# A change to a kernel

A Trainium2 kernel in raw Bass. Each change is traced through the code before it is run; then its result is given, and at the end why.

## The inputs

From the reference program:

~~~python
D_MODEL = 2048
BATCH = 1
SEQ = 256
DEPTH = 1
D_HGRN = D_MODEL // 2
HGRN_HEAD_DIM = 128
HGRN_HEADS = D_HGRN // HGRN_HEAD_DIM
D_CONV = D_MODEL - D_HGRN
D_MIX = D_HGRN + D_CONV
CONV_WIDTH = 3
CHUNK = 64
D_FF = -(-8 * D_MODEL // (3 * 256)) * 256
EPS = 1e-6
SPLIT_SIZES = (D_HGRN, D_HGRN, D_HGRN, D_HGRN, D_HGRN, D_CONV, D_CONV, D_CONV)
D_IN_PROJ = sum(SPLIT_SIZES)
SPLIT_OFFSETS = [int(o) for o in np.cumsum(SPLIT_SIZES)[:-1]]
N_HEADS_MLA = 8
Q_LORA_RANK = 512
KV_LORA_RANK = 512
QK_NOPE_DIM = 128
QK_ROPE_DIM = 64
QK_HEAD_DIM = QK_NOPE_DIM + QK_ROPE_DIM
V_HEAD_DIM = 128
MLA_WIDTH = N_HEADS_MLA * V_HEAD_DIM
N_HEADS_SB = 8
SB_HEAD_DIM = 128
SB_WIDTH = N_HEADS_SB * SB_HEAD_DIM
D_FF_2 = -(-8 * D_MODEL // (3 * 256)) * 256
D_IN = Q_LORA_RANK + KV_LORA_RANK + QK_ROPE_DIM + 3 * SB_WIDTH + 2 * D_MODEL
Q_BLOCK = 128
ROPE_THETA = 10000.0
_drawn_inputs = setup_inputs
def setup_inputs(seed=0):
    out = dict(first_inputs(seed))
    for name, value in second_inputs(seed + 1).items():
        if name != "x":
            out[name + "_2"] = value
    return out
def setup_inputs(seed=0):
    import zlib
    import numpy as np
    out = dict(_drawn_inputs(seed))
    spreads = {}
    factors = {'hgrn_norm_w': 6.934,
     'ffn_norm_w': 4.356,
     'final_norm_w': 2.677,
     'g_norm1_2': 7.138,
     'g_norm2_2': 4.209,
     'g_q_latent_2': 8.0,
     'g_kv_latent_2': 8.0,
     'g_q_head_2': 8.0,
     'g_k_head_2': 8.0}
    for name, (base, spread) in spreads.items():
        noise = np.random.default_rng([zlib.crc32(name.encode()), seed]).standard_normal(out[name].shape)
        drawn = base * np.exp(spread * noise) if base else spread * noise
        out[name] = __import__('jax').numpy.asarray(drawn.astype(out[name].dtype))
    for name, factor in factors.items():
        out[name] = (out[name] * factor).astype(out[name].dtype)
    return out
~~~

## The kernel

This version passes the check below. Parts that the changes do not touch are left out, as marked.

~~~python
from contextlib import ExitStack
import numpy as np
import concourse.bass as bass
from concourse import mybir
F32 = mybir.dt.float32
F32R = mybir.dt.float32r
U8 = mybir.dt.uint8
ALU = mybir.AluOpType
ACT = mybir.ActivationFunctionType
AX_X = mybir.AxisListType.X
ds = bass.ds
P = 128
S = 256
TT = S // P
D = 2048
KT = D // P
NB = 512
# ... lines 18 to 21 left out
DH = 1024
HEADS = DH // P
FF = 5632
FKT = FF // P
GH_HEADS = 2
GROUPS = HEADS // GH_HEADS
GW = GH_HEADS * P
LEVELS = 7
# ... lines 30 to 36 left out
def level_matrices():
    r = np.arange(P)[:, None]
    t = np.arange(P)[None, :]
    fwd, bwd, masks = [], [], []
# ... lines 41 to 51 left out
def shape_constants():
    r = np.arange(P)[:, None]
    t = np.arange(P)[None, :]
    levels, masks = level_matrices()
    before = (r < t).astype(np.float32)
# ... lines 57 to 74 left out
    def done(self, ins):
        ins.then_inc(self.sem, 1)
        self.n += 1
        self.eng.wait_ge(self.sem, self.n + self.shift)
# ... lines 79 to 83 left out
def build_program(nc, a, out):
    V, A, T = nc.vector, nc.scalar, nc.tensor
    with ExitStack() as ctx:
        def sb(name, shape, dt=F32, stack=ctx):
            return stack.enter_context(nc.sbuf_tensor(name, shape, dt))
        def sem(name):
            return ctx.enter_context(nc.semaphore(name))
# ... lines 91 to 96 left out
        with ExitStack() as use:
            h_e = sb("h_e", [P, 2, 2, 4 * P], stack=use)
            h_kd = sb("h_kd", [P, 2, 4 * P], stack=use)
# ... lines 100 to 105 left out
        masks = sb("masks", [P, 8 * P], U8)
# ... lines 107 to 113 left out
        small = sb("small", [P, 6, 32])
        mod = sb("mod", [P, KT])
        ident = plain[:, 0:P]
        after = plain[:, P:2 * P]
# ... lines 118 to 160 left out
        with ExitStack() as use:
# ... lines 162 to 164 left out
            h_k = sb("h_k", [P, TT, 2, GW], stack=use)
            h_q = sb("h_q", [P, TT, GW], stack=use)
            g_lo = sb("g_lo", [P, TT, 2, GW], F32R, stack=use)
            h_qT = sb("h_qT", [P, 4 * P], stack=use)
            h_kT = sb("h_kT", [P, 2, 4 * P], stack=use)
            h_a = sb("h_a", [P, 4 * P], stack=use)
            h_c = sb("h_c", [P, 4 * P], stack=use)
            h_o = sb("h_o", [P, 4 * P], stack=use)
            h_sq = sb("h_sq", [P, 4 * P], stack=use)
# ... lines 174 to 214 left out
        with ExitStack() as use:
            acc = use.enter_context(nc.psum_tensor("acc", [P, 2, TT, NB], F32))
            tp = use.enter_context(nc.psum_tensor("tp", [P, 2, NB], F32))
            aux = use.enter_context(nc.psum_tensor("aux", [P, 2, NB], F32))
# ... lines 219 to 231 left out
        ada_used, ada_summed, ada_col, ada_kept = sem("ada_used"), sem("ada_summed"), sem("ada_col"), sem("ada_kept")
# ... lines 233 to 258 left out
        def sp_chunk(sp, c, i, per, src, n=NB):
# ... lines 260 to 294 left out
        def sp_pairs(sp, name, n, src, also=None):
# ... lines 296 to 331 left out
        def norm_squares_only(act, n, t, src=None, into=None):
            A.activation((xn if into is None else into)[:, t], (x if src is None else src)[:, t], ACT.Square, accum_out=small[:, 0, t:t + 1]).then_inc(sq_done, 1)
            act.wait_ge(sq_done, TT * n + t + 1)
        def norm_root(act, n):
            act.wait_ge(var_ready, n + 1)
            A.activation(small[:, 3, 0:TT], small[:, 2, 0:TT], ACT.Sqrt).then_inc(root_ready, 1)
        def root_step(dve, cd, ss, v, r, y, tmp, width, ready, rooted, value):
            cd.done(V.tensor_scalar(v, ss, 1.0 / width, EPS, ALU.mult, ALU.add))
# ... lines 340 to 343 left out
            cd.done(V.tensor_scalar(tmp, tmp, -0.5, 1.5, ALU.mult, ALU.add))
            cd.done(V.tensor_tensor(y, y, tmp, ALU.mult))
        def norm_steps(dve, cd, n):
            dve.wait_ge(sq_done, TT * (n + 1))
            root_step(dve, cd, *(small[:, j, 0:TT] for j in (0, 1, 2, 3, 4)), D, var_ready, root_ready, n + 1)
# ... lines 349 to 352 left out
        def root_table(act):
            A.activation(small[:, 4, 31:32], cols[:, 0:1], ACT.Sqrt)
        def act_norm_root(act, n, w):
            act.wait_ge(var_ready, n)
            A.activation(small[:, 3, 0:w], small[:, 2, 0:w], ACT.Sqrt).then_inc(root_ready, 1)
        def dve_norm_root(dve, cd, n, w):
            v, r, y, tmp = (small[:, j, 0:w] for j in (1, 2, 3, 4))
# ... lines 360 to 363 left out
            cd.done(V.scalar_tensor_tensor(out=y, in0=tmp, scalar=1.5, in1=y, op0=ALU.add, op1=ALU.mult))
# ... lines 365 to 367 left out
        def dve_norm_spread(dve, src, js):
            for j in js:
                c = slice(SPREAD[j], SPREAD[j + 1])
                for t in range(TT):
                    V.tensor_scalar(xn[:, t, c], src[:, t, c], small[:, 3, t:t + 1], None, ALU.mult).then_inc(norm_scaled, 1)
# ... lines 373 to 380 left out
        def pe_operand(pe, g0, n, src, only=None):
            for g in range(n) if only is None else only:
# ... lines 383 to 385 left out
                for kk in range(CK):
                    for t in range(TT):
                        col = (CK * g + kk) * P
                        ins = T.transpose(tp[:, G % 2, kk * S + t * P:kk * S + (t + 1) * P],
                                          src[:, t, col:col + P], ident)
                ins.then_inc(tp_ready, 1)
        def act_operand(act, g0, n, scale, bias=None, only=None):
            for g in range(n) if only is None else only:
# ... lines 394 to 397 left out
                for kk in range(CK):
                    m = CK * g + kk
                    A.activation(stage[:, G % 2, kk], tp[:, G % 2, kk * S:(kk + 1) * S], ACT.Identity,
# ... lines 401 to 407 left out
        def dve_operand(dve, cd, g0, n, kt0, only=None):
# ... lines 409 to 422 left out
        def pe_normed(pe, op, n):
            def operand(g):
# ... lines 425 to 427 left out
                for kk in range(CK):
                    for t in range(TT):
                        c = (CK * g + kk) * P
                        dst = tp[:, G % 2, kk * S + t * P:kk * S + (t + 1) * P]
                        ins = T.transpose(dst, xn[:, t, c:c + P], ident)
# ... lines 433 to 457 left out
        def dve_ada(dve, cd, n, i, k, ring):
# ... lines 459 to 462 left out
            for kk in range(CK):
# ... lines 464 to 466 left out
                else:
                    ins = V.scalar_tensor_tensor(out=ada_acc[:], in0=ring[:, j, kk], scalar=cact[:, m:m + 1],
                                                 in1=ada_acc[:], op0=ALU.mult, op1=ALU.add)
# ... lines 470 to 474 left out
            if k == 7:
                if n in ADA_PLAIN and not later(i):
                    dve.sem_inc(ada_folded)
                else:
                    dve.wait_ge(ada_kept, i + n) if n or later(i) else None
                    cd.done(V.transpose(aux[:, 1], ada_acc[:]))
                    V.tensor_reduce(ada_part[:], aux[:, 1].rearrange("p (b t) -> p b t", t=32), AX_X, ALU.add).then_inc(ada_folded, 1)
        def pe_ada(pe, n, i):
            pe.wait_ge(ada_folded, i + n + 1)
            if n or later(i):
                pe.wait_ge(ada_kept, i + n)
            if n in ADA_PLAIN and not later(i):
                for f in range(4):
                    mm = T.matmul(aux[:, 1, f:f + 1], ada_acc[:, f * P:(f + 1) * P], ones[:, 0:1], start=True, stop=True)
            else:
                mm = T.matmul(aux[:, 1, 0:16], quarters, ada_part[:], start=True, stop=True)
            mm.then_inc(ada_col, 1)
        def dve_ada_keep(dve, n, i):
            dve.wait_ge(ada_col, i + n + 1)
            c = ds(i * 4 + 4 * n, 4)
            if n in ADA_PLAIN and not later(i):
                V.tensor_tensor(ada[:, c], aux[:, 1, 0:4], bada[:, c], ALU.add).then_inc(ada_kept, 1)
            else:
                sums = aux[:, 1, 0:16].rearrange("p (c r) -> p r c", r=4)
                for r in range(4):
                    q = slice(32 * r, 32 * r + 32)
                    ins = V.tensor_tensor(ada[q, c], sums[q, r], bada[q, c], ALU.add)
                ins.then_inc(ada_kept, 1)
        def dve_ada_at(dve, cd, n, ring, before=True):
# ... lines 504 to 509 left out
        def pe_ada_at(pe, n, before=True):
# ... lines 511 to 517 left out
        IN1 = ((DH, ACT.Copy), (2 * DH, ACT.Copy), (0, ACT.Silu), (3 * DH, ACT.Copy))
        REC = (((4 * DH, ACT.Silu), (DH + NB, ACT.Copy), (2 * DH + NB, ACT.Copy)),
               ((NB, ACT.Silu), (3 * DH + NB, ACT.Copy), (4 * DH + NB, ACT.Silu)),
               ((6 * DH, ACT.Copy), (7 * DH, ACT.Copy), (5 * DH, ACT.Copy)),
               ((6 * DH + NB, ACT.Copy), (7 * DH + NB, ACT.Copy), (5 * DH + NB, ACT.Copy)))
        r0 = small[:, 5, 8:8 + TT]
        def x_piece(sp, j):
            c = slice(j * NB, (j + 1) * NB)
# ... lines 526 to 558 left out
        def pe_start(pe):
            pe.wait_ge(s_ident, 16)
            pe.wait_ge(s_gain, 16)
            T.transpose(aux[:, 0, 0:16], rows[0:16, 0], ident[0:16, 0:16]).then_inc(s_tr, 1)
        def pe_columns(pe):
            pe.wait_ge(s_const, 11 * 16)
            T.transpose(aux[:, 1, 0:C_END], rows[0:C_END, 0], ident[0:C_END, 0:C_END])
            T.transpose(aux[:, 0, P:P + 96], rows[0:96, 1], ident[0:96, 0:96]).then_inc(s_tr, 1)
        def act_start(act):
# ... lines 568 to 570 left out
            A.activation(small[:, 4, 1:2], small[:, 4, 0:1], ACT.Identity)
        def act_columns(act):
            act.wait_ge(s_tr, 2)
            A.activation(cact[:], aux[:, 1, C_C:C_C + KT], ACT.Silu).then_inc(s_cact, 1)
        def dve_start(dve):
            V.memset(small[:, 4, 0:1], 0.0).then_inc(s_zero, 1)
            dve.wait_ge(s_tr, 1)
            V.tensor_copy(cols[:, 0:16], aux[:, 0, 0:16]).then_inc(s_cols, 1)
        def dve_columns(dve):
            dve.wait_ge(s_tr, 2)
            V.tensor_copy(cols[:, 16:C_END], aux[:, 1, 16:C_END]).then_inc(s_cols, 1)
            V.tensor_copy(bada[:], aux[:, 0, P:P + 96]).then_inc(s_cols, 1)
        def dve_tables(dve, part):
            dve.wait_ge(s_table, 3 * 16)
            if part == 0:
                V.tensor_copy(masks[:], masks_in[:]).then_inc(s_cols, 1)
# ... lines 587 to 624 left out
        def dve_in1(dve, cd):
            for c in range(32):
# ... lines 627 to 635 left out
                if c == 8:
                    norm_steps(dve, cd, 0)
                    cd.done(V.tensor_copy(r0, small[:, 3, 0:TT]))
                    for t in range(TT):
                        dve.sem_inc(norm_ready)
# ... lines 641 to 671 left out
        h_sem = {n: sem("rec_" + n) for n in ("abs", "exp", "ln", "k", "split", "tr", "trq", "x", "e", "d", "s", "a", "o", "var", "root", "blk", "copied", "alone", "y")}
        def PR(c0, g):
            return proj[:, :, ds(g * GW + c0, GW)]
        def zz(g):
            return proj[:, :, DH:3 * DH].rearrange("p t (d n) -> p t d n", d=2)[:, :, :, ds(g * GW, GW)]
        NX = LEVELS + 3
        ST = LEVELS + 1
        XS = ST // 2
# ... lines 680 to 682 left out
        def sp_rec(sp):
            for g in range(GROUPS):
# ... lines 685 to 703 left out
        def act_rec_keys(act, g):
            act.wait_ge(h_sem["k"], g * 2 + 1)
            A.activation(h_k[:], h_k[:], ACT.Exp, scale=-1.0).then_inc(h_sem["k"], 1)
# ... lines 707 to 710 left out
        def act_rec_e(act, g, s):
            act.wait_ge(h_sem["x"], XS * g + s // 2 + 1)
            if s >= 2:
                act.wait_ge(h_sem["d"], 4 * (ST * g + s - 1))
            elif g:
                act.wait_ge(h_sem["d"], 4 * ST * g)
# ... lines 717 to 720 left out
        def act_rec_root(act, g):
            act.wait_ge(h_sem["var"], g + 1)
            A.activation(small[:, 3, 0:4], small[:, 2, 0:4], ACT.Sqrt).then_inc(h_sem["root"], 1)
        def act_rec(act):
            E_AT = {6: (0, 1), 8: (2, 3), 10: (4,), 11: (5,), 14: (6,), 15: (7,)}
            for g in range(GROUPS):
                last = g == GROUPS - 1
# ... lines 728 to 751 left out
        def dve_rec_keys(dve, cd, g):
# ... lines 753 to 756 left out
            cd.done(V.tensor_copy(h_q[:], PR(0, g)))
            dve.wait_ge(h_sem["ln"], g + 1)
            for t in range(TT):
                ins = V.scalar_tensor_tensor(out=h_k[:, t], in0=zz(g)[:, t], scalar=0.0, in1=h_g[:, t], op0=ALU.max, op1=ALU.add)
# ... lines 761 to 766 left out
            for t in range(TT):
                cd.done(V.tensor_scalar(g_hi[:, t], zz(g)[:, t], 1.0, None, ALU.mult))
        def dve_rec_split(dve, g):
            for t in range(TT):
                ins = V.tensor_tensor(g_lo[:, t], zz(g)[:, t], g_hi[:, t].bitcast(F32), ALU.subtract)
            ins.then_inc(h_sem["split"], 1)
        def dve_trq(dve, g, j):
# ... lines 774 to 787 stand in the diff
                cd.done(V.copy_predicated(h_a[:].rearrange("p (x n) -> p x n", x=4), mk, aux[:, s % 2].rearrange("p (x n) -> p x n", x=4)))
                dve.sem_inc(h_sem["a"])
            else:
# ... lines 791 to 797 stand in the diff
                left, right = ((lambda ap, j=j, h=h: ap.rearrange("p (b two h) -> p b two h", two=2, h=h)[:, :, j, :]) for j in range(2))
            else:
                left, right = (lambda ap: ap[:, 0:GW]), (lambda ap: ap[:, GW:2 * GW])
            V.tensor_tensor(left(kd), left(h_kT[:, 0]), left(e[:, 0]), ALU.mult).then_inc(h_sem["d"], 1)
            V.tensor_tensor(right(kd), right(h_kT[:, 1]), right(e[:, 1]), ALU.mult).then_inc(h_sem["d"], 1)
            V.tensor_tensor(right(qd), right(h_qT[:]), right(e[:, 0]), ALU.mult).then_inc(h_sem["d"], 1)
            V.tensor_tensor(left(qd), left(h_qT[:]), left(e[:, 1]), ALU.mult).then_inc(h_sem["d"], 1)
# ... lines 805 to 811 stand in the diff
            sq = h_sq[:].rearrange("p (x n) -> p x n", x=4)
            cd.done(V.tensor_tensor(sq, o_heads, o_heads, ALU.mult))
            cd.done(V.tensor_reduce(ss, sq, AX_X, ALU.add))
            cd.done(V.tensor_scalar(v, ss, 1.0 / P, EPS, ALU.mult, ALU.add))
            V.reciprocal(r, v).then_inc(h_sem["var"], 1)
        def dve_rec_y(dve, cd, g):
            v, y, tmp = (small[:, j, 0:4] for j in (1, 3, 4))
            dve.wait_ge(h_sem["root"], g + 1)
            cd.done(V.tensor_tensor(tmp, y, y, ALU.mult))
            cd.done(V.tensor_tensor(tmp, tmp, v, ALU.mult))
            cd.done(V.tensor_scalar(tmp, tmp, -0.5, 1.5, ALU.mult, ALU.add))
            cd.done(V.tensor_tensor(y, y, tmp, ALU.mult))
            cd.done(V.tensor_tensor(o_heads, o_heads, y.unsqueeze(2).to_broadcast([P, 4, P]), ALU.mult))
# ... lines 825 to 830 stand in the diff
                last = g == GROUPS - 1
                for k in range(RC):
                    dve_chunk(dve, rec_chunk(g, k), 0, 4 * RC)
                    if k == 0 and g:
                        dve_rec_norm(dve, cd, g - 1)
                    if k == 2:
                        dve_trq(dve, g, 0)
                        dve_trq(dve, g, 1)
                    if k == 3:
# ... lines 840 to 851 stand in the diff
                        dve_decay(dve, g, s)
                    if g < 2 and k in ADA_REC:
                        dve_ada(dve, cd, A_REC + g, 0, ADA_REC[k], ada_ring0)
                    if not last:
                        if k == 17:
                            dve_rec_keys(dve, cd, g + 1)
# ... lines 858 to 863 left out
                    else:
                        if k == 7:
                            dve_conv_input(dve, 0)
                        if k == 15:
                            dve.wait_ge(h_sem["x"], XS * GROUPS)
                            V.memset(cv_u[:], 0.0).then_inc(cv["zero"], 1)
                        if 19 <= k < 23:
                            dve_conv(dve, cd, k - 19)
                        if k == 23:
                            dve_conv_input(dve, 1)
        def pe_rec(pe):
# ... lines 875 to 881 stand in the diff
                    ins = T.transpose(tp[:, j % 2, x4 * P:(x4 + 1) * P], src[:, h * P:(h + 1) * P], ident)
                ins.then_inc(h_sem["tr"], 1)
# ... lines 884 to 890 stand in the diff
                        pe.wait_ge(acc_free[1], 2)
                if g or j:
                    pe.wait_ge(h_sem["e"], ST * g + 2 * j)
                for d in range(2):
                    for t in range(TT):
                        lev = d * NX + (2 * j if j < 3 else LEVELS - 1 + 2 * t)
                        for h in range(GH_HEADS):
                            for part, gg in enumerate((g_hi, g_lo)):
# ... lines 899 to 916 stand in the diff
                    ins = T.matmul(aux[:, s % 2, x4 * P:(x4 + 1) * P], kd[:, x4 * P:(x4 + 1) * P],
# ... lines 918 to 924 stand in the diff
                    pe.wait_ge(h_sem["blk"], 5)
                if g == GROUPS - 1:
                    pe.wait_ge(cv["y"], 3)
                v = PR(3 * DH, g)
                for x4 in range(4):
                    t, h = x4 // 2, x4 % 2
                    vh = [v[:, tt, h * P:(h + 1) * P] for tt in range(TT)]
                    o = tp[:, 0, x4 * P:(x4 + 1) * P]
                    T.matmul(o, h_a[:, x4 * P:(x4 + 1) * P], vh[t], start=True, stop=False)
                    x4o = (x4 + 2) % 4
                    ins = T.matmul(o, h_c[:, x4o * P:(x4o + 1) * P], vh[1 - t], start=False, stop=True)
                ins.then_inc(h_sem["o"], 1)
            for g in range(GROUPS):
                last = g == GROUPS - 1
                pe.wait_ge(h_sem["k"], g * 2 + 2)
                if g:
                    pe.wait_ge(h_sem["copied"], g)
                transposed(g, 0)
                transposed(g, 1)
                for k in range(RC):
# ... lines 945 to 948 left out
                            pe.wait_ge(acc_free[0], 2)
                    if k == 8:
                        pe.wait_ge(h_sem["blk"], 3 * g + 1)
                    if k == 16:
                        pe.wait_ge(h_sem["e"], ST * (g + 1))
                    pe_chunk(pe, rec_chunk(g, k), 0, 4 * RC, acc[:, k // 16], CK * (k % 8), k % 8 == 0, k % 8 == 7)
# ... lines 955 to 966 stand in the diff
                        scores(g, (k - 5) // 2)
                    if k in (7, 11):
                        exponents(g, 2 if k == 7 else 3)
                    if last:
                        if k == 16:
                            pe_conv(pe, 0)
# ... lines 973 to 978 left out
        yr = proj[:, :, 4 * DH:5 * DH]
        cb, cc, ch = (proj[:, :, j * DH:(j + 1) * DH] for j in (5, 6, 7))
        CV_HALF = HEADS // 2
        def conv_bank(m):
            return (tp if m < CV_HALF else aux)[:, m % 2]
        def pe_conv(pe, m):
# ... lines 985 to 991 stand in the diff
            for j, src in enumerate((cc, cb)):
                for t in range(TT):
                    ins = T.transpose(conv_bank(m)[:, (2 * j + t) * P:(2 * j + t + 1) * P], src[:, t, m * P:(m + 1) * P], ident)
            ins.then_inc(cv["tr"], 1)
        def act_conv(act, m):
            if m == 0:
# ... lines 998 to 1004 left out
        def dve_conv_input(dve, half):
            dve.wait_ge(h_sem["blk"], 9 if half == 0 else 11)
            c = slice(half * NB, (half + 1) * NB)
            V.tensor_tensor(cc[:, :, c], cc[:, :, c], ch[:, :, c], ALU.mult).then_inc(cv["u"], 1)
        def dve_conv(dve, cd, m):
            u, y = cv_u[:, m % 2], cv_y[:, m % 2]
            dve.wait_ge(cv["evac"], 2 * m + 2)
            for j in (0, 2):
                w = cols[:, C_CONV + 8 * j + m:C_CONV + 8 * j + m + 1]
                cd.done(V.scalar_tensor_tensor(out=y, in0=u[:, j:S + j], scalar=w, in1=y, op0=ALU.mult, op1=ALU.add))
# ... lines 1015 to 1017 left out
            V.tensor_tensor(l, y, h.bitcast(F32), ALU.subtract).then_inc(cv["y"], 1)
        WK = (4, 5, 0, 1, 2, 3, 6, 7)
        LEFT = (((op2_hi, op2_lo), 0), ((op2_hi, op2_lo), 2)) + tuple(((op_hi, op_lo), kt) for kt in (0, 2, 4, 6, 12, 14))
        def sp_out1(sp):
            for c in range(32):
                b, k = c // 8, c % 8
                sp_chunk(sp, CH["out1"] + c, 0, 32, w_out[WK[k]][:, :, b * NB:(b + 1) * NB])
                if c in (5, 7, 10, 15):
                    if c == 5:
                        sp.wait_ge(h_sem["a"], GROUPS * (ST + 1))
                    x_piece(sp, (5, 7, 10, 15).index(c))
        def act_out1(act):
            scale = col(C_HN)
            for c in range(32):
                if c == 3:
                    act_rec_readout(act, 3 * GROUPS - 1)
                    act_rec_root(act, GROUPS - 1)
                act_chunk(act, CH["out1"] + c, 0, 32)
                if c == 3:
                    act_operand(act, OG["rec"], 4, scale, only=[0, 1])
# ... lines 1038 to 1046 left out
        def dve_out1(dve, cd):
            readout = readout_add(dve, "out1")
            for c in range(32):
                dve_chunk(dve, CH["out1"] + c, 0, 32)
                if c == 1:
                    dve_copied(dve, GROUPS - 1)
                    dve_rec_norm(dve, cd, GROUPS - 1)
                if c == 2:
                    dve_operand(dve, cd, OG["rec"], 4, 0, only=[0, 1])
                    dve_rec_y(dve, cd, GROUPS - 1)
# ... lines 1057 to 1070 left out
        def pe_out1(pe, ahead):
# ... lines 1072 to 1074 left out
            for c in range(32):
                b, k = c // 8, c % 8
                if k == 0:
                    if b < 2:
                        pe.wait_ge(h_sem["blk"], 3 * GROUPS - 1 + b)
# ... lines 1080 to 1090 left out
                if c == 0:
                    pe.wait_ge(h_sem["copied"], GROUPS)
# ... lines 1093 to 1106 left out
        def readout_add(dve, name):
            def f(i, m):
# ... lines 1109 to 1111 left out
                V.tensor_tensor(xs, xs, acc[:, (BL[name] + m) % 2], ALU.add).then_inc(acc_free[(BL[name] + m) % 2], 1)
# ... lines 1113 to 1160 left out
        def act_gu(act, n, feed, roots=None):
            name, f = f"gu{n}", ff[n]
            p0 = BL[name] % 2
            def pair(i):
                for m in range(2):
                    for k in range(8):
# ... lines 1167 to 1175 left out
                        if m == 1 and k == 1:
# ... lines 1177 to 1181 left out
                            if roots:
                                for t in range(TT):
                                    ins = A.activation(f_g[:, t], acc[:, p0, t], ACT.Silu, scale=small[:, 3, t:t + 1])
# ... lines 1185 to 1188 left out
                            act.sem_inc(acc_free[p0])
# ... lines 1190 to 1192 left out
        def dve_product(dve, n, i, roots=None):
# ... lines 1194 to 1199 left out
            if roots:
                for t in range(TT):
                    ins = V.scalar_tensor_tensor(out=f_a[:, t], in0=acc[:, p1, t], scalar=small[:, 3, t:t + 1],
# ... lines 1203 to 1207 left out
            dve.sem_inc(acc_free[p1])
        def dve_turn(dve, n, i):
            V.transpose(f_g[:].rearrange("p t n -> p (t n)"), f_a[:].rearrange("p t n -> p (t n)")).then_inc(ff[n]["tr"], 1)
        def dve_gu(dve, cd, n, feed, roots=None, begun=None):
# ... lines 1212 to 1214 left out
            def pair(i, with_ada):
                if with_ada and not isinstance(i, int):
                    cd.enter(i, 1, 9)
                for m in range(2):
                    for k in range(8):
# ... lines 1220 to 1225 left out
                        if roots and not later(i) and m == 1 and k == 0:
                            norm_steps(dve, cd, roots)
                            for t in range(TT):
                                dve.sem_inc(norm_ready)
# ... lines 1230 to 1258 left out
        def pool_row_out(pool, n, base):
            pool.wait_ge(ada_kept, base // 4 + 4)
            pool.dma_start(gate_rows[n].rearrange("(k p) -> p k", p=P), ada[:, base:base + KT], allow_slow_non_contiguous=True).then_inc(row_out, 16)
        def pool_row_in(pool, n):
            pool.wait_ge(row_out, 16 * n + 16)
            pool.dma_start(gt_row[:], gate_rows[n].unsqueeze(0).to_broadcast([P, D])).then_inc(row_in, 16)
# ... lines 1265 to 1273 left out
        def act_dn(act, n):
            f, c0 = ff[n], CH[f"dn{n}"]
            for j in range(STEPS):
# ... lines 1277 to 1286 left out
                if n == 1 and j == 38:
                    root_table(act)
                    act.wait_ge(x_added, 2)
                    for t in range(TT):
                        part_squares(act, x, 0, t, 0, slice(0, HALF), xn[:, 0], 1 + t)
                    act.wait_ge(xw_ready, TT)
                    for t in range(TT):
                        part_squares(act, xw2, 1, t, 0, slice(0, HALF), xn[:, 0], 3 + t)
        def dve_dn(dve, cd, n, lo_done, readout, roots=None):
# ... lines 1296 to 1330 left out
        def dve_modulation(dve, cd, base, gain, kept):
            dve.wait_ge(ada_kept, kept)
            cd.done(V.scalar_tensor_tensor(out=mod[:], in0=ada[:, base:base + KT], scalar=1.0, in1=cols[:, gain:gain + KT], op0=ALU.add, op1=ALU.mult))
# ... lines 1334 to 1348 left out
        EPS_ROW = small[:, 5, 12:16]
# ... lines 1350 to 1352 left out
        def readout_dn1(dve):
            def f(q, m):
                j = 2 * q + m
                c = slice(j * NB, (j + 1) * NB)
                p = (BL["dn1"] + m) % 2
                if j < 2:
                    dn_done(dve, "dn1", q, m)
                    V.tensor_tensor(x[:, :, c], x[:, :, c], acc[:, p], ALU.add).then_inc(x_added, 1)
                    dve.wait_ge(x_added, j + 1)
                    dve.sem_inc(acc_free[p])
                    return
                for t in range(TT):
# ... lines 1365 to 1368 left out
                    V.tensor_tensor(x[:, t, c], x[:, t, c], acc[:, p, t], ALU.add).then_inc(x_added, 1)
                    dve.wait_ge(x_added, 2 * j - 1 + t)
                    V.tensor_tensor(xw2[:, t, c], x[:, t, c], wrow[:, c], ALU.mult).then_inc(xw_ready, 1)
                dve.sem_inc(acc_free[p])
            return f
        def act_norm_first(act):
            c2, c3 = slice(2 * NB, 3 * NB), slice(3 * NB, D)
# ... lines 1376 to 1388 left out
        def dve_norm_first(dve, cd):
# ... lines 1390 to 1395 left out
            ss, w, v = small[:, 0], small[:, 0, 0:4], small[:, 1, 0:4]
            cd.done(V.tensor_reduce(ss[:, 2:6], parts[:, :, :, 0:3].rearrange("p k t j -> p (k t) j"), AX_X, ALU.add))
            cd.done(V.scalar_tensor_tensor(out=ss[:, 0:2], in0=ss[:, 2:4], scalar=EPS, in1=ss[:, 4:6], op0=ALU.mult, op1=ALU.add))
            cd.done(V.scalar_tensor_tensor(out=v, in0=w, scalar=1.0 / D, in1=EPS_ROW, op0=ALU.mult, op1=ALU.add))
            dve_norm_root(dve, cd, 3, 4)
            dve_norm_spread(dve, xw2, (0, 1))
        def act_norm_second(act):
            for t in range(TT):
                act.wait_ge(added, 4 + t)
                part_squares(act, x, 0, t, 3, slice(3 * NB, D), xn[:, 1], 18 + t)
            act_norm_root(act, 4, TT)
        def dve_norm_second(dve, cd):
            dve.wait_ge(part_done, 11 + 8)
            ss, v = small[:, 0, 0:TT], small[:, 1, 0:TT]
            cd.done(V.tensor_reduce(ss, parts[:, 0], AX_X, ALU.add))
            cd.done(V.tensor_scalar(v, ss, 1.0 / D, EPS, ALU.mult, ALU.add))
# ... lines 1412 to 1421 left out
        FREE0 = SB0 + 3 * DH
# ... lines 1423 to 1498 left out
        SEGS = ((0, slice(0, P)), (1, slice(P, TRI)))
# ... lines 1500 to 1504 left out
        k_sq = proj[:, :, FREE0:FREE0 + DH].rearrange("p t (h n) -> p t h n", h=HEADS)
        def causal_product(dst, left, right):
            T.matmul(dst[:, 0:P], left[0], right[:, 0:P], start=True, stop=True)
            T.matmul(dst[:, P:S], left[0], right[:, P:S], start=True, stop=False)
            return T.matmul(dst[:, P:S], left[1], right[:, S:TRI], start=False, stop=True)
# ... lines 1510 to 1516 left out
        def act_latent_squares(act, l):
            act.wait_ge(acc_free[bank2(l)], freed2(l))
            for t in range(TT):
                A.activation(xn[:, t, l * LAT:(l + 1) * LAT], proj[:, t, l * LAT:(l + 1) * LAT], ACT.Square,
                             accum_out=small[:, 0, 2 * l + t:2 * l + t + 1]).then_inc(lt["sq"], 1)
        def act_latent_root(act):
            act.wait_ge(lt["var"], 1)
            A.activation(small[:, 3, 0:4], small[:, 2, 0:4], ACT.Sqrt).then_inc(lt["root"], 1)
        def act_latent(act, j):
            act.wait_ge(lt["tr"], j + 1)
            for kk in range(CK):
                m = C_GQL + CK * j + kk
                A.activation(latent(j)[:, kk], tp[:, j % 2, kk * S:(kk + 1) * S], ACT.Copy, scale=cols[:, m:m + 1]).then_inc(lt["ev"], 1)
# ... lines 1530 to 1533 left out
        def act_pe(act):
            act.wait_ge(lt["tr"], LG + 1)
            A.activation(k_pe, tp[:, 0, 0:P].rearrange("p (t n) -> p t n", t=TT), ACT.Copy).then_inc(lt["ev"], 1)
            act.wait_ge(lt["ev"], CK * LG + 1)
            for t in range(TT):
                A.activation(q_sq[:, t, 0:ROPE], k_pe[:, t], ACT.Square, accum_out=small[:, 5, t:t + 1]).then_inc(lt["sq"], 1)
# ... lines 1540 to 1556 left out
        def act_mla(act, g, at):
# ... lines 1558 to 1561 left out
            if at == 3:
                act.wait_ge(ml["tr"], g + 1)
                A.activation(m_qk[:, :, 0:S], tp[:, :, 0:S], ACT.Copy, scale=cols[:, C_GQH:C_GQH + 1]).then_inc(ml["qk"], 1)
                A.activation(m_qk[:, :, S:], tp[:, :, S:], ACT.Copy).then_inc(ml["qk"], 1)
# ... lines 1566 to 1573 left out
            if at == 8:
                act.wait_ge(ml["ptr"], g + 1)
                A.activation(m_pt[:], tp[:, :, 0:TRI], ACT.Copy).then_inc(ml["pt"], 1)
        def act_stick(act, g, at):
            if at == 2:
                if g == 0:
                    act.wait_ge(ml["o"], GROUPS)
# ... lines 1581 to 1586 left out
            if at == 6:
                act.wait_ge(sk["tr"], g + 1)
                A.activation(s_qk[:, :, 0:S], tp[:, :, 0:S], ACT.Copy, scale=float(P) ** -0.5).then_inc(sk["q"], 1)
            if at == 8:
                act.wait_ge(sk["z"], g + 1)
                A.activation(s_l[:], aux[:, :, 0:TRI], ACT.Abs).then_inc(sk["l"], 1)
# ... lines 1593 to 1599 left out
            if at == 14:
                act.wait_ge(sk["o"], g + 1)
                A.activation(y_b[:, 2 * g:2 * g + 2, :], aux[:, :, 0:S], ACT.Copy).then_inc(sk["op"], 1)
        def act_second(act):
            h2 = lambda g: act_operand(act, OG["h2"], 8, lambda m: mod[:, m:m + 1], lambda m: ada[:, m:m + 1], only=[g])
            merged = lambda g: act_operand(act, OG["merged"], 8, None, only=[g])
            for G in range(G_END):
# ... lines 1607 to 1646 left out
                if G == G_SB + 2:
# ... lines 1648 to 1650 left out
                    A.activation(small[:, 3, 0:32], small[:, 2, 0:32], ACT.Sqrt).then_inc(ml["root"], 1)
# ... lines 1652 to 1689 left out
        def dve_latent_root(dve, cd):
            dve.wait_ge(lt["sq"], 4)
            root_step(dve, cd, *(small[:, j, 0:4] for j in (0, 1, 2, 3, 4)), LAT, lt["var"], lt["root"], 1)
            for l in range(2):
                for t in range(TT):
                    c = proj[:, t, l * LAT:(l + 1) * LAT]
                    V.tensor_scalar(c, c, small[:, 3, 2 * l + t:2 * l + t + 1], None, ALU.mult).then_inc(lt["ready"], 1)
# ... lines 1697 to 1714 left out
        def dve_mla(dve, cd, g, at):
            if at == 3:
# ... lines 1717 to 1719 left out
                V.tensor_copy(m_rt[0:ROPE], aux[0:ROPE]).then_inc(ml["kr"], 1)
# ... lines 1721 to 1727 left out
            if at == 6:
                dve.wait_ge(ml["e"], g * 4 + 4)
                cd.done(V.reciprocal(m_st[:, 0], m_st[:, 2]))
                for t, seg in SEGS:
                    n = seg.stop - seg.start
                    V.tensor_tensor(m_s[:, :, seg], m_s[:, :, seg], m_st[:, 0, :, t:t + 1].to_broadcast([P, GH_HEADS, n]), ALU.mult).then_inc(ml["p"], 1)
            if at == 10:
# ... lines 1735 to 1737 left out
                V.tensor_tensor(l, aux[:, :, 0:S], h.bitcast(F32), ALU.subtract).then_inc(ml["op"], 1)
        def dve_stick(dve, cd, g, at):
            if at == 6:
                dve.wait_ge(sk["q"], g + 1)
                V.tensor_copy(s_qk[:, :, S:2 * S], tp[:, :, S:2 * S]).then_inc(sk["k"], 1)
# ... lines 1743 to 1748 left out
            if at == 11:
                dve.wait_ge(sk["b"], g + 1)
                dve.wait_ge(sk["tail"], g + 1)
                V.tensor_tensor(s_b[:], s_b[:], tp[:, :, 0:TRI], ALU.subtract).then_inc(sk["w"], 1)
# ... lines 1753 to 1755 left out
        def dve_second(dve, cd, out_readout):
            merged = lambda g: dve_operand(dve, cd, OG["merged"], 8, 0, only=[g])
            after = dve_second_steps(dve, "in2", xw2)
            for G in range(G_END):
# ... lines 1760 to 1766 left out
                if G in (9, 10):
                    t = G - 9
                    V.tensor_scalar(x[:, t], xw2[:, t], small[:, 3, TT + t:TT + t + 1], None, ALU.mult).then_inc(x1_ready, 1)
# ... lines 1770 to 1783 left out
                if G == G_UP + 6:
# ... lines 1785 to 1789 left out
                    dve_rope_sums(cd, m_kr[:].unsqueeze(2), 1).then_inc(ml["kp"], 1)
# ... lines 1791 to 1794 left out
                if G in (G_UP + 9, G_UP + 10):
                    t = G - G_UP - 9
                    dve.wait_ge(ml["sq"], 1)
                    V.tensor_reduce(small[:, 0, 8 * t:8 * t + 8], q_sq[:, t].rearrange("p (h n) -> p h n", h=HEADS), AX_X, ALU.add).then_inc(ml["sum"], 1)
# ... lines 1799 to 1807 left out
                if G == G_SB + 2:
# ... lines 1809 to 1815 left out
                    dve.sem_inc(ml["root"])
# ... lines 1817 to 1821 left out
                if G in (G_PP + 2, G_PP + 3):
                    if G == G_PP + 2:
                        dve.wait_ge(sk["op"], GROUPS)
# ... lines 1825 to 1829 left out
                if n is not None and 24 <= n < 32:
# ... lines 1831 to 1835 left out
                    if half:
                        dve.wait_ge(acc_free[p], freed2(n))
                        dve.wait_ge(acc_free[bank2(n - 1)], freed2(n - 1))
                        V.tensor_tensor(gate_cols(j), gate_cols(j), mine, ALU.add).then_inc(gated, 1)
# ... lines 1840 to 1866 left out
        def pe_mla(pe, g, at):
            if at == 0:
# ... lines 1869 to 1872 left out
                else:
                    pe.wait_ge(lt["ev"], CK * LG + 1)
                    pe.wait_ge(ada_kept, A_GU2)
# ... lines 1876 to 1907 left out
        def pe_stick(pe, g, at):
            if at == 3:
# ... lines 1910 to 1912 left out
                else:
                    pe.wait_ge(ml["pt"], GROUPS)
# ... lines 1915 to 1919 left out
            if at == 5:
# ... lines 1921 to 1924 left out
                else:
                    pe.wait_ge(ml["op"], GROUPS)
# ... lines 1927 to 1961 left out
        def pe_second(pe, h2):
            n = 0
            for G in range(G_END):
# ... lines 1965 to 1982 left out
                elif G < G_OUT:
                    k = (G - G_PP) % 4
                    if (G - G_PP) % 8 < 4:
                        pe.wait_ge(ml["op"], GROUPS)
# ... lines 1987 to 2058 left out
        def _(dve):
# ... lines 2060 to 2068 left out
            def readout2(name, q0):
                def f(i, m):
# ... lines 2071 to 2079 left out
                    if j == 3:
                        for t in range(TT):
# ... lines 2082 to 2087 left out
                            V.tensor_tensor(x[:, t, c], x[:, t, c], gt_tmp[:, t], ALU.add).then_inc(added, 1)
                        dve.sem_inc(acc_free[p])
                        dve.wait_ge(added, q0 + j + TT)
                        return
                    V.tensor_tensor(gt_tmp[:], acc[:, p], gt_row[:, c].unsqueeze(1).to_broadcast([P, TT, NB]), ALU.mult).then_inc(acc_free[p], 1)
                    dve.wait_ge(acc_free[p], (BL[name] + j) // 2 + 1)
                    V.tensor_tensor(x[:, :, c], x[:, :, c], gt_tmp[:], ALU.add).then_inc(added, 1)
# ... lines 2095 to 2126 left out
        def _(pool):
            pool_row_loads(pool)
            pool.wait_ge(chunk_used, CH["dn1"] + 8)
            pool.dma_start(wrow[:], a["final_norm_w"].unsqueeze(0).to_broadcast([P, D])).then_inc(s_row, 16)
# ... lines 2131 to 2134 left out
            pool.dma_start(m_gq[:], a["g_q_head_2"][:, NOPE:QH].to_broadcast([P, ROPE])).then_inc(m_gain, 16)
            pool.dma_start(m_gk[:], a["g_k_head_2"][:, NOPE:QH].to_broadcast([P, ROPE])).then_inc(m_gain, 16)
# ... lines 2137 to 2156 left out
~~~

## The check

Each version is built for the chip and then run in the instruction-level simulator with its race detector on. The run must end, and the outputs must be finite and agree with the reference within bounds. A version can fail by a data race, a semaphore race, a deadlock, NaN or inf, wrong values, a read of memory that it has not written, or a refusal by the build. The simulator fills memory that was never written with NaN and refuses most reads of bytes that still belong to an earlier tile.

## Change 1, to the kernel above

~~~diff
--- before.py
+++ after.py
@@ -774,14 +774,15 @@
             dst = (h_qT[:], h_kT[:, 0], h_kT[:, 1])[j]
             dve.wait_ge(h_sem["tr"], g * 3 + j + 1)
             V.tensor_copy(dst, tp[:, j % 2]).then_inc(h_sem["trq"], 1)
-        def dve_eye(dve, cd, g):
-            dve.wait_ge(h_sem["s"], g * (ST + 1) + 1)
-            dve.sem_inc(h_sem["alone"])
-            eye = masks[:, LEVELS * P:(LEVELS + 1) * P].unsqueeze(1).to_broadcast([P, 4, P])
-            cd.done(V.copy_predicated(h_a[:].rearrange("p (x n) -> p x n", x=4), eye, aux[:, 1].rearrange("p (x n) -> p x n", x=4)))
-            dve.sem_inc(h_sem["a"])
+        diag = small[:, 5, 16:20]
+        def dve_diagonal(dve, cd, g):
+            dve.wait_ge(h_sem["k"], g * 2 + 2)
+            tk = h_sq[:].rearrange("p (t n) -> p t n", t=TT)
+            cd.done(V.tensor_tensor(tk, h_k[:, :, 0], h_k[:, :, 1], ALU.add))
+            cd.done(V.tensor_tensor(tk, tk, h_q[:], ALU.mult))
+            cd.done(V.tensor_reduce(diag, h_sq[:].rearrange("p (x n) -> p x n", x=4), AX_X, ALU.add))
         def dve_keep(dve, cd, g, s):
-            dve.wait_ge(h_sem["s"], g * (ST + 1) + s + 2)
+            dve.wait_ge(h_sem["s"], g * ST + s + 1)
             if s < LEVELS:
                 dve.sem_inc(h_sem["alone"])
                 mk = masks[:, s * P:(s + 1) * P].unsqueeze(1).to_broadcast([P, 4, P])
@@ -791,7 +792,8 @@
                 V.tensor_copy(h_c[:], aux[:, s % 2]).then_inc(h_sem["a"], 1)
         def dve_decay(dve, g, s):
             dve.wait_ge(h_sem["e"], ST * g + s + 1)
-            dve.wait_ge(h_sem["s"], g * (ST + 1) + max(s, 1))
+            if g or s >= 2:
+                dve.wait_ge(h_sem["s"], g * ST + max(s - 1, 0))
             kd, qd, e = h_kd[:, s % 2], h_qd[:, s % 2], h_e[:, s % 2]
             if s < LEVELS:
                 h = P >> (s + 1)
@@ -805,7 +807,13 @@
         o_heads = h_o[:].rearrange("p (x n) -> p x n", x=4)
         def dve_copied(dve, g):
             dve.wait_ge(h_sem["o"], g + 1)
-            V.tensor_copy(h_o[:], tp[:, 0]).then_inc(h_sem["copied"], 1)
+            v = PR(3 * DH, g)
+            for x4 in range(4):
+                t, h = x4 // 2, x4 % 2
+                c = slice(x4 * P, (x4 + 1) * P)
+                ins = V.scalar_tensor_tensor(out=h_o[:, c], in0=v[:, t, h * P:(h + 1) * P], scalar=diag[:, x4:x4 + 1],
+                                             in1=tp[:, 0, c], op0=ALU.mult, op1=ALU.add)
+            ins.then_inc(h_sem["copied"], 1)
         def dve_rec_norm(dve, cd, g):
             dve.wait_ge(h_sem["copied"], g + 1)
             ss, v, r = (small[:, j, 0:4] for j in (0, 1, 2))
@@ -825,6 +833,7 @@
             dve.wait_ge(h_sem["blk"], 1 if g < 2 else 6)
             V.tensor_tensor(PR(4 * DH, g), PR(4 * DH, g), h_o[:].rearrange("p (t n) -> p t n", t=TT), ALU.mult).then_inc(h_sem["y"], 1)
         def dve_rec(dve, cd):
+            cd.done(V.memset(h_a[:], 0.0))
             D_AT = {6: (0, 1), 8: (2,), 10: (3,), 12: (4,), 14: (5,), 16: (6,), 18: (7,)}
             dve.wait_ge(s_cols, 5)
             for g in range(GROUPS):
@@ -840,12 +849,10 @@
                         if g < 3:
                             dve_ada_keep(dve, A_IN1 + g, 0)
                         dve_trq(dve, g, 2)
-                        dve.wait_ge(h_sem["trq"], g * 4 + 3)
-                        V.tensor_tensor(h_kd[:, 1], h_kT[:, 0], h_kT[:, 1], ALU.add).then_inc(h_sem["trq"], 1)
                     if k == 4 and g:
                         dve_rec_y(dve, cd, g - 1)
                     if k == 5:
-                        dve_eye(dve, cd, g)
+                        dve_diagonal(dve, cd, g)
                     if k >= 8 and k % 2 == 0:
                         dve_keep(dve, cd, g, k // 2 - 4)
                     for s in D_AT.get(k, ()):
@@ -875,7 +882,7 @@
             pe.wait_ge(s_cols, 5)
             def transposed(g, j):
                 if j == 2:
-                    pe.wait_ge(h_sem["trq"], g * 4 + 1)
+                    pe.wait_ge(h_sem["trq"], g * 3 + 1)
                 for x4 in range(4):
                     t, h = x4 // 2, x4 % 2
                     src = (h_q[:, t], h_k[:, t, 0], h_k[:, t, 1])[j]
@@ -884,7 +891,7 @@
             def exponents(g, j):
                 if j == 0:
                     pe.wait_ge(h_sem["split"], g + 1)
-                    pe.wait_ge(h_sem["trq"], g * 4 + 3)
+                    pe.wait_ge(h_sem["trq"], g * 3 + 3)
                     if g:
                         pe.wait_ge(h_sem["blk"], 3 * g)
                     else:
@@ -899,18 +906,12 @@
                                 ins = T.matmul(ex[:, 2 * d + t, h * GW:(h + 1) * GW], gg[:, t, d, h * P:(h + 1) * P],
                                                levels[:, lev * P:(lev + 2) * P], start=part == 0, stop=part == 1)
                 ins.then_inc(h_sem["x"], 1)
-            def eye(g):
-                pe.wait_ge(h_sem["trq"], g * 4 + 4)
-                if g:
-                    pe.wait_ge(h_sem["a"], g * (ST + 1))
-                pe.wait_ge(ada_kept, min(g + 1, 3))
-                for x4 in range(4):
-                    ins = T.matmul(aux[:, 1, x4 * P:(x4 + 1) * P], h_kd[:, 1, x4 * P:(x4 + 1) * P],
-                                   h_qT[:, x4 * P:(x4 + 1) * P], start=True, stop=True)
-                ins.then_inc(h_sem["s"], 1)
             def scores(g, s):
                 pe.wait_ge(h_sem["d"], 4 * (ST * g + s + 1))
-                pe.wait_ge(h_sem["a"], g * (ST + 1) + max(s, 1))
+                if g or s >= 2:
+                    pe.wait_ge(h_sem["a"], g * ST + max(s - 1, 0))
+                if s == 1:
+                    pe.wait_ge(ada_kept, min(g + 1, 3))
                 kd, qd = h_kd[:, s % 2], h_qd[:, s % 2]
                 for x4 in range(4):
                     y4 = x4 if s < LEVELS else (x4 + 2) % 4
@@ -918,7 +919,7 @@
                                    qd[:, y4 * P:(y4 + 1) * P], start=True, stop=True)
                 ins.then_inc(h_sem["s"], 1)
             def output(g):
-                pe.wait_ge(h_sem["a"], (g + 1) * (ST + 1))
+                pe.wait_ge(h_sem["a"], (g + 1) * ST)
                 if g < 2:
                     pe.wait_ge(acc_free[1], 2)
                 else:
@@ -955,12 +956,11 @@
                     if k == 1:
                         if g < 3:
                             if g:
-                                pe.wait_ge(h_sem["a"], g * (ST + 1))
+                                pe.wait_ge(h_sem["a"], g * ST)
                             pe_ada(pe, A_IN1 + g, 0)
                         transposed(g, 2)
                     if k == 3:
                         exponents(g, 0)
-                        eye(g)
                     if k == 5:
                         exponents(g, 1)
                     if 5 <= k <= 19 and k % 2:
@@ -985,7 +985,7 @@
             if m in (0, CV_HALF):
                 pe.wait_ge(cv["u"], 1 + m // CV_HALF)
             if m == CV_HALF:
-                pe.wait_ge(h_sem["a"], GROUPS * (ST + 1))
+                pe.wait_ge(h_sem["a"], GROUPS * ST)
                 pe.wait_ge(h_sem["blk"], 3 * GROUPS)
             elif m >= 2:
                 pe.wait_ge(cv["y"], m - 1)
~~~

### Trace

1. The hunks in order.
   - `dve_eye` becomes `dve_diagonal`: it reads `h_k` and `h_q`, writes `h_sq` and new `diag = small[:, 5, 16:20]`. One `alone` and one `a` increment go, with the wait on `s` and the read of `aux[:, 1]`.
   - `dve_keep` waits on `s` at `g * ST + s + 1`.
   - `dve_decay` waits on `s` at `g * ST + max(s - 1, 0)`, skipped for g=0, s<2.
   - `dve_copied` makes four `scalar_tensor_tensor` from `proj`, `diag` and `tp[:, 0]` into `h_o`, with one `copied` increment.
   - `dve_rec` starts with a memset of `h_a`; the sum into `h_kd[:, 1]` and its `trq` increment go; the k=5 call is replaced.
   - PE: the `trq` waits go from stride 4 to 3; `eye` goes; `scores`, `output`, the k=1 wait and `pe_conv` are recounted on `a`.

2. `trq`. The increments left are one per `dve_trq`, so 3 per group. `transposed(g, 2)` waits for `g * 3 + 1`: 1, 4, 7, 10, the j=0 copy of each group, which frees `tp` bank 0. `exponents(g, 0)` waits for `g * 3 + 3`: 3, 6, 9, 12, all three copies. The recount is consistent.

3. `s`. Constants: LEVELS=7, ST=8, GROUPS=4. PE increments once per `scores`, at k=5,7,...,19 for s=0..7, so 8 per group. `dve_keep` waits for 1..8 in group 0 and 25..32 in group 3, which matches its own score. `dve_decay(g, s)` rewrites `h_kd[:, s % 2]`, last read by score s-2. For g=0, s=2 it waits for 1, which is score 0; for g=0, s=7 it waits for 6, score 5. For g=1, s=0 or 1 it waits for 8, the whole previous group. Each reuse is covered.

4. Does `dve_decay(0, 0)` lose its order behind the copies into `h_qT` and `h_kT`, since the eye wait used to imply them? The Trainium skill's page "VectorE: DVE Perf Modes" states that the drain does not make a same-engine read after write safe. The line `dve.wait_ge(h_sem["e"], ST * g + s + 1)` remains; `e` follows `x`, and `exponents(g, 0)` begins only after `trq` reaches `g * 3 + 3`. The chain passes through all three copies, so this closes.

5. PSUM in `scores`. Score s writes `aux[:, s % 2]`. For g=0, s=2 it waits for `a` 1, the keep of s=0; s=7 waits for 6, the keep of s=5. For g=1, s=0 and s=1 wait for 8. Score 1 also waits for `ada_kept` at 1, 2, 3, 3, so the adaptation columns in `aux[:, 1]` have been read first. The early use of that bank by `pe_ada` at k=1 waits for `a` at `g * ST`. These closures hold.

6. New operands of the diagonal. `dve_diagonal` waits for `k` at `g * 2 + 2`, the same value at which PE starts reading the keys. The first add gives `[P, TT, GW]`, as does `h_q`; the second multiplies in place after `cd.done`; the reduce gives four columns in x4 order, two tokens tiles by two heads. The product q·(k0+k1) summed over a head is what the removed matmul put on its diagonal. `dve_copied` then adds v times that scalar to the output. It has one PSUM tensor input, `tp[:, 0, c]`, and an SBUF tensor plus an SBUF `[P, 1]` scalar, all starting at partition 0, which is legal on VectorE.

7. `diag` lifetime. Group g writes it at k=5, with completion waits. The norm of group g-1 runs at k=0 of group g, and it waits for `copied`, so the old `diag` is read before k=5. For g=3 the printed `dve_copied(dve, GROUPS - 1)` is in `dve_out1` at c=1, and nothing rewrites `diag` between. Other owners of `small[:, 5, 16:20]` in left-out lines cannot be settled; the printed uses in that row are at columns 0, 1, 8, 9 and 12 to 15.

8. `h_a`. The memset supplies zeros where no mask selects, so the old diagonal write is not needed for initialised bytes. It stands ahead of the `s_cols` wait; the bytes it shares with an earlier tile, if any, are in left-out allocation lines and are not decided here.

9. `a`, counted for every wait. With eye gone, the increments are those of `dve_keep`: s=0..6 by `dve.sem_inc(h_sem["a"])`, s=7 by `.then_inc(h_sem["a"], 1)`. That gives 8 per group: 8, 16, 24, 32. `output` waits for `(g + 1) * ST`, 8 to 32, satisfied. The k=1 wait is at most 16. `pe_conv` at m=4 waits for 32, satisfied.

10. Is every user of `a` among the hunks? `sp_out1` holds `if c == 5:` and `sp.wait_ge(h_sem["a"], GROUPS * (ST + 1))`. No hunk touches it, since the last one is in `pe_conv`. Its value is 4 × 9 = 36. Under the old code the groups ended at 9, 18, 27, 36, so it was met exactly; now the last increment is number 32. Printed increments are only in `dve_keep`, and the old exact waits of `output` leave no room for hidden ones during the recurrence.

11. Following that wait: SP issues out1 chunks c=0..5 and then stands at the wait for 36. Chunks 6 and on, and the `x_piece` loads, come later in the same SP stream. `dve_chunk` and `act_chunk` in the out1 loops of 32 need those chunks, and PE needs their processed form. No engine can raise `a` by another 4, because all four groups are already done. DVE, ACT and PE then stop behind SP.

12. Weighing: the stale target 36 against a maximum of 32 is certain on every schedule. Possible overlaps of the early memset of `h_a` or of the `diag` columns rest on unprinted lines and would show earlier if real, but nothing printed supports them. The forecast is a run that gets through the recurrence and never leaves the output projection, with SP waiting for ever.

Verdict before the run: it deadlocks (chance of passing: 3 in 100).

### Result

The version deadlocked.

~~~text
DeadlockException: Deadlock detected!
simulate(): machine quiescent with 38 timeline(s) still parked — deadlock:
  core 0 I-11405: parked on SemWait { wait: SyncWait { sync_type: semaphore, id: 114, ant_name: Some("lo_ready"), wait_mode: sem_ge_imm, wait_value: Some(135), wait_reg: None }, receive_overhead_ns: 29 }
  core 0 I-18939: parked on SemWait { wait: SyncWait { sync_type: semaphore, id: 115, ant_name: Some("chunk_used"), wait_mode: sem_ge_imm, wait_value: Some(344), wait_reg: None }, receive_overhead_ns: 8 }
  core 0 I-2654: parked on SemWait { wait: SyncWait { sync_type: semaphore, id: 111, ant_name: Some("raw_ready2"), wait_mode: sem_ge_imm, wait_value: Some(544), wait_reg: None }, receive_overhead_ns: 4 }
  core 0 I-369: parked on SemWait { wait: SyncWait { sync_type: semaphore, id: 158, ant_name: Some("rec_a"), wait_mode: sem_ge_imm, wait_value: Some(36), wait_reg: None }, receive_overhead_ns: 0 }
  core 0 I-6249: parked on SemWait {
~~~

## Trying a fix

Steps 10 and 11 found it: I-369 parks on `rec_a` at 36, the untouched `GROUPS * (ST + 1)` in `sp_out1`, while the keeps raise `a` to 32. The other parked waits shown fit its followers; the message is cut. No other printed wait keeps the old stride.

~~~diff
--- before.py
+++ after.py
@@ -1025,5 +1025,5 @@
                 if c in (5, 7, 10, 15):
                     if c == 5:
-                        sp.wait_ge(h_sem["a"], GROUPS * (ST + 1))
+                        sp.wait_ge(h_sem["a"], GROUPS * ST)
                     x_piece(sp, (5, 7, 10, 15).index(c))
         def act_out1(act):
~~~

The target becomes 32, raised by the last `dve_keep` of the last group, so it still holds the `x_piece` loads behind the same event as before. The risk is what the stall hid: an unprinted wait on `alone`, which lost one increment per group, another owner of `small[:, 5, 16:20]`, or a race on the later read of `proj` in `dve_copied`. Nothing printed shows any of these, so passing is likely. Chance of passing: 82 in 100.

The patched version passed the check.

The patched version passed, so the stale target was the only fault that this check finds; the version was not run on a chip. The patch cures the fault: the `x_piece` loads again wait for the last keep of the last group, and neither an overlap nor a part of the change is given up. The doubts about unprinted lines, namely those on `alone` and on the `diag` columns, did not show as a fault in the run.

## Why change 1 failed

The rule that decides the case comes from the code: a `wait_ge` target must not exceed the sum of the increments that can come before it. Before the change the removed increment of `dve_eye` was one of the nine of each group, so the wait in `sp_out1` named the last keep of the last group. The repair names that same event under the new count.

A chip would hang too (not run): the Trainium skill's page "Debugging Trainium Hangs" lists unsatisfiable semaphore waits as a cause of hangs.

The trace in hindsight. The forecast before the run was right. Step 10 decided it by finding the unrecounted user of `a`; step 9 supplied the total, and step 11 followed the stall to the other engines.

Step 7, on other owners of `small[:, 5, 16:20]`, and step 8, on the bytes under the early memset of `h_a`, left doubts that rested on left-out lines. Both are settled for the simulator by the patched version, which passes with the same lines; nothing about them is settled for a chip.

To carry over. When a change removes one increment per group from a semaphore, list every wait on that semaphore in all engine streams, including those in later phases outside the edited functions, and compare each target with the new count of the increments that can come before it.
